# A change to a kernel

A Trainium2 kernel in raw Bass. Each change is traced through the code before it is run; then its result is given, and at the end why.

## The inputs

From the reference program:

~~~python
D_MODEL = 2048
BATCH = 1
SEQ = 256
DEPTH = 2
N_MIXERS = 2
N_RET_LAYERS = (DEPTH + 1) // 2
N_POOL_LAYERS = DEPTH // 2
EPS = 1e-6
N_RET_HEADS = 8
RET_QK_DIM = D_MODEL
RET_V_DIM = 2 * D_MODEL
RET_HEAD_QK = RET_QK_DIM // N_RET_HEADS
RET_HEAD_V = RET_V_DIM // N_RET_HEADS
RET_GATE_DIM = RET_V_DIM
RET_IN_COLS = 2 * RET_QK_DIM + RET_V_DIM + RET_GATE_DIM
RET_CHUNK = 128
ROPE_BASE = 10000.0
POOL_WIDTH = 2 * D_MODEL
POOL_WINDOWS = (2, 4, 8, 16)
POOL_GROUPS = len(POOL_WINDOWS)
POOL_GROUP_DIM = POOL_WIDTH // POOL_GROUPS
DEPTH_2 = 1
CHUNK = 64
PLE_DIM = 256
DN_HEADS = 16
DN_HEAD_DIM = 128
DN_WIDTH = DN_HEADS * DN_HEAD_DIM
SHORT_CONV = 4
CONV_CH = D_MODEL
CONV_KERNEL = 31
N_BRANCHES = 2
IN_SIZES = (3 * DN_WIDTH,
            DN_WIDTH,
            DN_HEADS,
            DN_HEADS,
            2 * CONV_CH,
            CONV_CH,
            N_BRANCHES * D_MODEL)
IN_COLS = sum(IN_SIZES)
_drawn_inputs = setup_inputs
def setup_inputs(seed=0):
    out = dict(first_inputs(seed))
    for name, value in second_inputs(seed + 1).items():
        if name != "x":
            out[name + "_2"] = value
    return out
def setup_inputs(seed=0):
    import zlib
    import numpy as np
    out = dict(_drawn_inputs(seed))
    spreads = {}
    factors = {'pool_b_grp': 8.0, 'b_gate_2': 8.0, 'b_dw_2': 3.751, 'ln_g_2': 2.978, 'ln_b_2': 8.0}
    for name, (base, spread) in spreads.items():
        noise = np.random.default_rng([zlib.crc32(name.encode()), seed]).standard_normal(out[name].shape)
        drawn = base * np.exp(spread * noise) if base else spread * noise
        out[name] = __import__('jax').numpy.asarray(drawn.astype(out[name].dtype))
    for name, factor in factors.items():
        out[name] = (out[name] * factor).astype(out[name].dtype)
    return out
~~~

## The kernel

This version passes the check below. Parts that the changes do not touch are left out, as marked.

~~~python
from contextlib import ExitStack
import concourse.bass as bass
import numpy as np
from concourse import mybir
F32 = mybir.dt.float32
F32R = mybir.dt.float32r
ALU = mybir.AluOpType
ACT = mybir.ActivationFunctionType
AX = mybir.AxisListType
P = 128
SEQ = 256
NT = SEQ // P
DM = 2048
EPS = 1e-6
NB = 512
QT = NB // P
KPC = 2
RING = 4
K16 = DM // (KPC * P)
K32 = 2 * K16
# ... lines 21 to 24 left out
POOL_WINDOWS = (2, 4, 8, 16)
# ... lines 26 to 29 left out
TAPS = 4
LONG = 31
BLK = 32
ROWS = BLK // 4
LV = 34
# ... lines 35 to 40 stand in the diff
D_PER, D_N = 4 * K16, 4
G_PER, G_N = 5 * K16, 4
Y_PER, Y_N = 2 * K16, 4
O_PER, O_N = 2 * K16, 2
E_PER = RING
E_REAL = 2
BLANK = E_PER - E_REAL
R_AT = 0
# ... lines 49 to 55 stand in the diff
O_AT = Y_AT + Y_PER * Y_N
E_AT = O_AT + O_PER * O_N
PG_AT = E_AT + E_PER
CHUNKS = PG_AT + O_PER * O_N
# ... lines 60 to 64 left out
SCALED = 2 * (LONG // 5)
WARM = 16
PAD = POOL_WINDOWS[-2]
ADD_AT = (9, 17)
# ... lines 69 to 74 stand in the diff
        return j % 6 // 2, j // 6 * 2 + j % 2
    return j // 4 % 3, 4 + j % 4
C_RN = 0
C_GN = C_RN + 16
# ... lines 79 to 88 left out
T_N1, T_R, T_N2, T_P, T_N3, T_D, T_Y, T_X3 = 0, 4, 12, 16, 24, 28, 32, 36
M_N1, M_N2, M_FN, M_N3, M_POST, M_PLE = range(6)
def build(nc, dram):
    with ExitStack() as outer:
        sem_of = {}
        def sem(name):
            if name not in sem_of:
                sem_of[name] = outer.enter_context(nc.semaphore(name))
            return sem_of[name]
        def sb(stack, name, shape, dt=F32):
            return stack.enter_context(nc.sbuf_tensor(name, shape, dt))
# ... lines 100 to 102 left out
        whi = sb(outer, "whi", [P, RING, KPC, NB], F32R)
        wlo = sb(outer, "wlo", [P, RING, KPC, NB], F32R)
        H = sb(outer, "H", [P, NT, DM])
        aHL = sb(outer, "aHL", [P, 16, 2, SEQ], F32R)
        aH, aL = aHL[:, :, 0], aHL[:, :, 1]
# ... lines 108 to 110 left out
        part = sb(outer, "part", [P, 6, NT, 4])
# ... lines 112 to 114 left out
        both = sb(outer, "both", [P, NT])
# ... lines 116 to 118 left out
        PS = outer.enter_context(nc.psum_tensor("PS", [P, 8, NB], F32))
# ... lines 120 to 122 left out
        with ExitStack() as s:
            oH = sb(s, "oH", [P, 32, SEQ], F32R)
            oL = sb(s, "oL", [P, 32, SEQ], F32R)
# ... lines 126 to 152 left out
                mH = sb(r, "mH", [P, 8, SEQ], F32R)
                mL = sb(r, "mL", [P, 8, SEQ], F32R)
                rrow = sb(r, "rrow", [P, SEQ])
# ... lines 156 to 161 stand in the diff
            flat_qkT = qkT[:].rearrange("p a h n -> p (a h) n")
        with ExitStack() as s:
            oaH = sb(s, "oaH", [P, 16, SEQ], F32R)
            oaL = sb(s, "oaL", [P, 16, SEQ], F32R)
            with ExitStack() as r:
# ... lines 167 to 209 left out
                with ExitStack() as b:
                    pEh = sb(b, "pEh", [P, NT, SEQ], F32R)
                    pEl = sb(b, "pEl", [P, NT, SEQ], F32R)
                oD_turned = sb(r, "oD_turned", [P, QT, SEQ])
                with ExitStack() as b:
                    pE = sb(b, "pE", [P, NT, SEQ])
                eE = sb(r, "eE", [P, E_REAL, NT, NB])
# ... lines 217 to 259 left out
        raw_in = [sem(f"raw_in{n}") for n in range(RING)]
        hi_done = sem("hi_done")
        lo_done = sem("lo_done")
        multiplied = sem("multiplied")
        t_ps, t_hi, t_lo = sem("t_ps"), sem("t_hi"), sem("t_lo")
# ... lines 265 to 268 left out
        h_out = sem("h_out")
        stored = sem("stored")
        rope_t, rope_done, qkT_ps, qkT_sb, sT_ps, sT_sb, v_sb, o_ps = (
            sem(n) for n in "rope_t rope_done qkT_ps qkT_sb sT_ps sT_sb v_sb o_ps".split())
        bst_done, rrs_done, on_sb, z_sb, oz_sb = (
            sem(n) for n in "bst_done rrs_done on_sb z_sb oz_sb".split())
        pu_lo, pu_sb, pool_step, rrow_in, pz_sb, mix_hi, mix_lo, pb_in, mz_add, mz_sb, pb_used = (
# ... lines 276 to 281 stand in the diff
        piece_ps, high_sb, sum_sb, conv0_sb, conv_tap, kqv_sb, dt_sub, dt_sb, sq_sb, sqn_sb, en_sb, gk_sb = (
            sem(n) for n in "piece_ps high_sb sum_sb conv0_sb conv_tap kqv_sb dt_sub dt_sb sq_sb sqn_sb en_sb gk_sb".split())
        scratch_out, dt_in, xn_in, u_in = (sem(n) for n in "scratch_out dt_in xn_in u_in".split())
        ee_sb, e_out = (sem(n) for n in "ee_sb e_out".split())
# ... lines 286 to 325 left out
        def pieces(y):
            return (slice(2, 4), slice(0, 1), slice(1, 2)) if y == 2 else (slice(0, 2), slice(2, 3), slice(3, 4))
        def steps_before(i, b):
            return sum(2 * (g + 5) for g in range(i)) + b * (i + 5)
        def heads(bank):
            return PS[:, bank:bank + 2].rearrange("p t (h n) -> p t h n", h=HG)
        def even_blocks(v):
            return v.rearrange("p t (b two m) -> p (t b) two m", two=2, m=BLK)[:, :, 0]
        def flat(v):
# ... lines 335 to 340 stand in the diff
        def _(sp):
            x = dram["x"].rearrange("(t p) n -> p t n", p=P)
            def chunk(q, s):
                sp.wait_ge(lo_done, q * RING + (s + 1))
                sp.dma_start(raw[:, s].rearrange("p k n -> p (k n)"), dram["stream"][q * RING + s]).then_inc(raw_in[s], 16)
            def piece(u):
                sp.dma_start(xT[:, 4 * u:4 * u + 4], dram["xT"][:, 4 * u:4 * u + 4]).then_inc(x_in[u], 16)
            def masks(lo, hi):
                sp.dma_start(dmask[:, lo:hi], dram["dmask"][:, lo:hi]).then_inc(mask_in, 16)
            piece(0)
            sp.dma_start(cols[:], dram["cols"]).then_inc(cols_in, 16)
# ... lines 352 to 354 left out
            for j in range(RING, 6 * RING):
                chunk(j // RING, j % RING)
                if j in (5, 7):
                    piece((j - 1) // 2)
                if 8 <= j < 12:
                    u = j - 8
                    sp.dma_start(H[:, :, u * NB:(u + 1) * NB], x[:, :, u * NB:(u + 1) * NB]).then_inc(x_in[4], 16)
                if j == 12:
                    sp.dma_start(rot[:], dram["rot"]).then_inc(rot_in, 16)
                if j == 13:
# ... lines 365 to 373 stand in the diff
                for s in range(E_REAL, E_PER):
                    sp.wait_ge(lo_done, q * RING + (s + 1))
                    sp.sem_inc(raw_in[s], 16)
            projection(EA_AT // RING)
            for i in range(2):
                for s in range(RING):
                    chunk(D_AT // RING + i, s)
            def decays_in(i):
                for t in range(NT):
                    rows = cum_rows[t:t + 1, bass.ds(i * HG, HG)].rearrange("a h n -> a (h n)")
                    sp.dma_start(dT[:, t].rearrange("p h n -> p (h n)"),
                                 rows.to_broadcast([P, NB])).then_inc(dt_in, 16)
            def delta_dma(i, first):
                q = i * (D_PER // RING) + (D_AT // RING + 2)
                for j in range(D_PER):
                    chunk(q + j // RING, j % RING)
                    if not first and j == 0:
                        sp.wait_ge(qk_sb, i)
                        decays_in(i)
                    if first and j == 11:
                        sp.wait_ge(cum_sb, 3)
                        sp.dma_start(cum_rows.rearrange("t h n -> (t h) n"), cumT[:]).then_inc(scratch_out, 16)
                        sp.wait_ge(scratch_out, 16)
                    if j == 12:
                        sp.wait_ge(sqn_sb, i * 2 + 1)
                        sp.dma_start(xi[:], dram["eye"]).then_inc(xn_in, 16)
                    if j == 13:
                        sp.wait_ge(a_sb, i + 1)
# ... lines 402 to 405 left out
                    if j == 14:
                        sp.wait_ge(scratch_out, i * 128 + 80)
# ... lines 408 to 410 left out
                    if j == LV - 7:
                        sp.wait_ge(inv_done, i + 1)
# ... lines 413 to 438 left out
        def _(pool):
# ... lines 440 to 487 left out
            def inverse(i):
                x = xn.rearrange("p (r c) -> p r c", c=BLK)
                pool.wait_ge(xn_in, i * 80 + 80)
                for n in range(BLK - 1):
                    rows, width = n // 4 + 1, BLK - 1 - n
                    at = i * (2 * BLK - 2) + 2 * n
# ... lines 494 to 543 left out
        def _(act):
            def split_hi(q, j, blank=0):
                s = j % RING
                act.wait_ge(raw_in[s], q * 16 + 16 * (j // RING + 1))
                act.wait_ge(multiplied, q * RING + (j + 1))
                nc.scalar.copy(whi[:, s], raw[:, s]).then_inc(hi_done, 1 + blank)
            def projection_hi(q, j):
                if j < E_REAL:
                    split_hi(q, RING + j, BLANK if j == E_REAL - 1 else 0)
            def t_split_hi(use, dst, kt, scale, bank=6, turned=None):
                for c in range(QT):
                    act.wait_ge(t_ps, use * 2 + (c // 2 + 1))
                    piece = half(bank, c) if turned is None else turned[:, c]
                    to = dst[:, bass.ds(kt + c, 1), :].rearrange("p a n -> p (a n)")
# ... lines 558 to 568 left out
            def quarter(v, b):
                return v[:, :, b * NB:(b + 1) * NB]
# ... lines 571 to 619 left out
            for b in range(4):
# ... lines 621 to 627 left out
                act.wait_ge(h_out, 2 + b + 1)
                squares(M_N2, b, quarter(H, b), junk[:, 0])
            def group(i, first):
                q = i * (P_PER // RING) + P_AT // RING
                for j in range(P_PER):
# ... lines 633 to 637 left out
                    if j in (7, 15):
# ... lines 639 to 643 left out
                        nc.scalar.copy(pU[:, b, :, PAD:], wide(b)[:, :, SEQ:]).then_inc(pu_lo, 1)
                    if j + 1 in SPLIT_AT:
                        b = SPLIT_AT.index(j + 1)
                        act.wait_ge(t_lo, (T_P + 2 * i) * QT)
                        act.wait_ge(pool_step, steps_before(i, b + 1))
                        nc.scalar.copy(mH[:, b * QT:(b + 1) * QT], pU[:, b, :, PAD:]).then_inc(mix_hi, 1)
                    if j in (23, 31):
                        done(act, q, j)
# ... lines 652 to 655 left out
            def group_tail(i, w):
                t_split_hi(i * 2 + (T_P + w), oH, i * 8 + 4 * w, lambda c: i * 8 + (C_PS + 4 * w + c),
                           turned=mz_turned[:, w])
# ... lines 659 to 680 stand in the diff
                done(act, q, u)
                nc.scalar.copy(to, PS[:, 2 * u:2 * u + 2]).then_inc(sem_to, 1)
            qe = EA_AT // RING
            split_hi(qe, RING)
            projected(qe, 0, eE[:, 0], ee_sb)
            norm3(0)
            split_hi(qe, RING + 1)
            projected(qe, 1, eE[:, 1], ee_sb)
            split_hi(qe, RING + 2)
            norm3(1)
            split_hi(qe, RING + 3)
# ... lines 692 to 700 left out
            act.sem_inc(zb_sb, 1)
# ... lines 702 to 704 left out
            def delta_late(i, n):
# ... lines 706 to 713 left out
                if n == LV + 2:
# ... lines 715 to 720 left out
                    nc.scalar.copy(iU[:].rearrange("p t h n -> p (t h n)"), PS[:, 6:8].rearrange("p b n -> p (b n)")).then_inc(iu_sb, 1)
# ... lines 722 to 856 left out
            def gate_b(b):
                act.wait_ge(gate_add, b + (G_N + 1))
                to = (sg, sg1)[b % 2]
# ... lines 860 to 914 left out
            def placed(u):
                done(act, qe, u)
                bank = 4 - 2 * u
# ... lines 918 to 950 left out
        def _(dve):
            def split_lo(q, j, blank=0):
                s = j % RING
                dve.wait_ge(hi_done, q * RING + (j + 1))
                nc.vector.tensor_tensor(wlo[:, s], raw[:, s], whi[:, s].bitcast(F32),
                                        ALU.subtract).then_inc(lo_done, 1 + blank)
            def projection_lo(q, j):
                if j < E_REAL:
                    split_lo(q, RING + j, BLANK if j == E_REAL - 1 else 0)
            def turn(src, to, steps):
# ... lines 961 to 973 left out
            def t_split_lo(use, hi, lo, kt, scale, bank=6, turned=None, tiles=range(QT)):
                for c in tiles:
# ... lines 976 to 978 left out
                    to = lo[:, bass.ds(kt + c, 1), :].rearrange("p a n -> p (a n)")
# ... lines 980 to 987 left out
            def quarter(v, b):
                return v[:, :, b * NB:(b + 1) * NB]
# ... lines 990 to 1118 left out
            def group_tail(i, w):
                t_split_lo(i * 2 + (T_P + w), oH, oL, i * 8 + 4 * w, lambda c: i * 8 + (C_PS + 4 * w + c),
                           turned=mz_turned[:, w])
            def after_group(i, j, each):
                n = 16 // each
                w, m = divmod(j, n)
                if j == n:
                    group_tail(i, 0)
                if j == (2 * n if n > 4 else 9):
                    group_tail(i, 1)
                if w < 2:
                    if m == 0:
                        dve.wait_ge(mz_sb, i * 2 + (w + 1))
                    ins = turn(pZ[:, :, w * NB:(w + 1) * NB], mz_turned[:, w], range(each * m, each * (m + 1)))
                    if m == n - 1:
                        ins.then_inc(t_ps, 2)
            def window_sum(i, b, n):
                at, early = steps_before(i, b) + n, POOL_WINDOWS[i] - 1
# ... lines 1137 to 1151 left out
                else:
# ... lines 1153 to 1155 left out
                    nc.vector.scalar_tensor_tensor(out=u[:, :, early:], in0=u[:, :, early:], scalar=float(-POOL_WINDOWS[i]),
                                                   in1=v[:, :, PAD + early:], op0=ALU.mult, op1=ALU.add).then_inc(pool_step, 1)
                    dve.wait_ge(pool_step, at + 1)
                    nc.vector.tensor_tensor(u[:, :, 0:early], own_size, v[:, :, PAD:PAD + early], ALU.add).then_inc(pool_step, 1)
            def group(i, first):
                q = i * (P_PER // RING) + P_AT // RING
                for j in range(P_PER):
# ... lines 1163 to 1167 left out
                    for b in range(2):
                        if j == ADD_AT[b]:
                            dve.wait_ge(pu_lo, i * 2 + (b + 1))
                            u = pU[:, b, :, PAD:]
                            nc.vector.tensor_tensor(u, wide(b)[:, :, 0:SEQ], u, ALU.add).then_inc(pu_sb, 1)
                        if j in SUM_AT[b][:i + 3]:
                            window_sum(i, b, SUM_AT[b].index(j))
                        if j == SPLIT_AT[b]:
                            dve.wait_ge(mix_hi, i * 2 + (b + 1))
                            nc.vector.tensor_tensor(mL[:, b * QT:(b + 1) * QT], pU[:, b, :, PAD:],
                                                    mH[:, b * QT:(b + 1) * QT].bitcast(F32),
                                                    ALU.subtract).then_inc(mix_lo, 1)
                    if j in (35, 39):
# ... lines 1181 to 1185 left out
                        for t in range(NT):
                            ins = nc.vector.scalar_tensor_tensor(out=mz[:, t], in0=PS[:, 2 * w + t],
                                                                 scalar=cols[:, bass.ds(i * NT + (C_WIN + t), 1)],
                                                                 in1=pB[:, w * NB:(w + 1) * NB], op0=ALU.mult,
                                                                 op1=ALU.add)
                        ins.then_inc(mz_add, 1)
                        dve.wait_ge(pz_sb, i * 2 + (w + 1))
                        dve.wait_ge(mz_add, i * 2 + (w + 1))
                        gate = pZ[:, :, w * NB:(w + 1) * NB]
                        nc.vector.tensor_tensor(gate, mz[:], gate, ALU.mult).then_inc(mz_sb, 1)
                dve.sem_inc(pb_used, 1)
# ... lines 1197 to 1217 stand in the diff
                else:
                    dve.wait_ge(h_out, 2 + 4 + 4)
# ... lines 1220 to 1225 stand in the diff
            row_total(M_N3)
            dve.wait_ge(row_sum, M_N3 + 1)
            dve.wait_ge(fn_t, 1)
            dve.wait_ge(row_ms, M_FN + 1)
            nc.vector.scalar_tensor_tensor(out=ms[:, M_N3], in0=ssq[:, M_N3], scalar=1.0 / DM, in1=ms[:, M_N3],
                                           op0=ALU.mult, op1=ALU.add).then_inc(row_ms, 1)
            dve.wait_ge(row_rstd, M_N3 + 1)
            def scaled(u):
                for t in range(NT):
                    nc.vector.tensor_scalar(XS[:, t, u * NB:(u + 1) * NB], H[:, t, u * NB:(u + 1) * NB], both[:, t:t + 1],
# ... lines 1236 to 1245 left out
            nc.vector.tensor_copy(quarter(H, 3), quarter(XS, 3)).then_inc(fn_t2, 1)
# ... lines 1247 to 1252 left out
            def add_bias(bank, to, n):
# ... lines 1254 to 1258 left out
                nc.vector.tensor_tensor(to[:], PS[:, bank:bank + 2],
                                        (bg1 if second else bg)[:, None, :].to_broadcast([P, NT, NB]),
                                        ALU.add).then_inc(gate_add, 1)
            def bias_decays():
                dve.wait_ge(ba_ps, 2)
                nc.vector.tensor_tensor(ad[:], PS[:, 5, 0:64].rearrange("p (t n) -> p t n", t=NT)[:, :, DN_HEADS:],
                                        dtb[:, None, :].to_broadcast([P, NT, DN_HEADS]), ALU.add).then_inc(ad_sb, 1)
# ... lines 1266 to 1336 left out
            def conv(i, y, k):
                at = (1, 0, 2)[y] * 16 * TAPS
# ... lines 1339 to 1455 left out
            def tap(i, k):
# ... lines 1457 to 1462 left out
                for c in range(QT):
# ... lines 1464 to 1468 left out
                    to = yl[:, c] if k < LONG - 1 else uT[:, i * QT + c]
# ... lines 1470 to 1477 left out
            def group_sum(i):
                dve.wait_ge(long_tap[QT - 1], own_taps(i + 1, 0))
                to = mean if i else rln
# ... lines 1481 to 1727 left out
        def _(pe):
            mm = nc.tensor.matmul
            def chunk_a(q, j, kt, hi, lo, bank, last, first=False, blank=0):
                s = j % RING
                if first:
                    pe.wait_ge(small_lo, 1)
                else:
                    pe.wait_ge(lo_done, q * RING + (RING + j + 1))
                for k in range(KPC):
                    if first and k:
                        pe.wait_ge(lo_done, RING + 1)
                    for t in range(NT):
                        out, tok = PS[:, bank + t], slice(t * P, (t + 1) * P)
                        mm(out, hi[:, kt + k, tok], whi[:, s, k], start=kt + k == 0, stop=False)
                        mm(out, hi[:, kt + k, tok], wlo[:, s, k], start=False, stop=False)
                        ins = mm(out, lo[:, kt + k, tok], whi[:, s, k], start=False, stop=last and k == KPC - 1)
                ins.then_inc(multiplied, 1 + blank)
            def chunk_half(q, j, kt, hi, lo, bank, t, last):
                s = j % RING
                pe.wait_ge(lo_done, q * RING + (RING + j + 1))
                out, tok = PS[:, bank + t], slice(t * P, (t + 1) * P)
# ... lines 1749 to 1766 left out
            def chunk_d(q, j, kt, order, ready):
                s = j % RING
                pe.wait_ge(lo_done, q * RING + (RING + j + 1))
                first, last = kt == 0, kt == (K16 - 1) * KPC
                for n, c in enumerate(order if first or last else [slice(0, QT)]):
                    if first:
                        pe.wait_ge(*ready[n])
                    tiles = range(c.start, c.stop)
# ... lines 1775 to 1791 left out
            def quarter(v, b):
                return v[:, :, b * NB:(b + 1) * NB]
# ... lines 1794 to 1803 left out
            def head(i, first):
                q = i * (R_PER // RING) + R_AT // RING
                for j in range(R_PER):
# ... lines 1807 to 1812 left out
                    if first and j == 18:
                        pe.wait_ge(rope_done, 2)
                        pe.wait_ge(t_lo, T_R * QT)
                        for e in range(4):
                            for t in range(NT):
                                at = (e % 2) * SEQ + t * P
# ... lines 1819 to 1828 left out
                    if j == (23 if first else 19):
# ... lines 1830 to 1835 left out
                        ins.then_inc(o_ps, 1)
# ... lines 1837 to 1839 left out
            for b in range(4):
                q = (RO_AT + b * K32) // RING
                pe.wait_ge(h_out, b + 1)
                for j in range(K32):
                    if b == 0 and j == K32 - 2:
                        pe.wait_ge(t_lo, (T_R + R_N) * QT)
                    chunk_a(q, j, j * KPC, oH, oL, 2 * (b % 2), j == K32 - 1)
            def group(i, first):
                q = i * (P_PER // RING) + P_AT // RING
                for j in range(4 * K16):
# ... lines 1850 to 1853 left out
                    if j == K16 and not first:
                        pe.wait_ge(mz_add, i * 2)
                    if b >= 2 and j % K16 == 0:
                        pe.wait_ge(pu_sb, i * 2 + (b - 1))
                    if first and j == 6:
                        pe.wait_ge(t_lo, (T_N2 + 4) * QT)
                    if b < 2:
                        chunk_w(q, j, (j % K16) * KPC, b, j % K16 == K16 - 1)
                    else:
                        chunk_a(q, j, (j % K16) * KPC, aH, aL, 2 * b, j % K16 == K16 - 1)
                    if first and j == 1:
                        pe.wait_ge(h_out, 2 + 4)
                        pe.wait_ge(t_lo, (T_N2 + 3) * QT)
                        transpose_tiles(quarter(H, 3), 0)
                for w in range(2):
                    for k in range(4):
                        if not w and k % 2 == 0:
                            pe.wait_ge(mix_lo, i * 2 + (k // 2 + 1))
                        chunk_a(q, 4 * K16 + 4 * w + k, k * KPC, mH, mL, 2 * w, k == 3)
            group(0, True)
# ... lines 1874 to 1888 stand in the diff
            pe.wait_ge(small_lo, 2)
            for u in range(E_REAL):
                pe.wait_ge(h_out, 4 + 5 + u)
                chunk_a(qe, u, 0, pEh, pEl, 2 * u, True, blank=BLANK if u == E_REAL - 1 else 0)
            norm3(0)
            def by_head(bank, lhsT, rhs, tiles=range(NT), rows=slice(0, P), at=0, width=P):
                for n, t in enumerate(tiles):
                    for h in range(HG):
                        ins = mm(PS[rows, bank + n, h * P + at:h * P + at + width], lhsT(t, h), rhs(t, h), start=h == 0,
                                 stop=True, skip_group_check=True)
                return ins
            def turn(bank, src):
# ... lines 1901 to 2026 left out
            def gated(i, first):
                q = i * (G_PER // RING) + G_AT // RING
                for j in range(G_PER):
                    b, k, last = j // K16, (j % K16) * KPC, j % K16 == K16 - 1
# ... lines 2031 to 2066 left out
            for j in range(8 * K16):
                b, k, last = j // K16, (j % K16) * KPC, j % K16 == K16 - 1
# ... lines 2069 to 2091 left out
                if j == LN_VAR:
                    pe.wait_ge(part_sb, PARTS + 6)
                    for n in range(4):
                        part = (ln_tmp[1] if n // 2 else sq_acc)[:, (n % 2) * SEQ:(n % 2 + 1) * SEQ]
# ... lines 2096 to 2164 left out
def chunks(w, columns):
    out = []
    for c in columns:
        block = np.concatenate([w[:, a:b] for a, b in c], axis=1) if isinstance(c, tuple) else w[:, c:c + NB]
        out.append(block.reshape(-1, KPC, P, NB).transpose(0, 2, 1, 3).reshape(-1, P, KPC * NB))
    return out
def stream(a):
    qk, v = RET_QK, 2 * DM
    w, out = a["ret_w_in"][0], []
    for h in range(RET_HEADS):
        parts = [chunks(w, [c])[0] for c in (((h * qk, (h + 1) * qk), (DM + h * qk, DM + (h + 1) * qk)), v + h * NB,
                                             v + RET_V + h * NB)]
        if h == 0:
            out += [np.stack([parts[b][k] for b, k in map(first_head, range(R_PER))])]
        else:
            out += parts
    whole = range(0, DM, NB)
    out += chunks(a["ret_w_out"][0], whole)
    w = a["pool_w_in"][0]
# ... lines 2184 to 2190 stand in the diff
    w = a["w_in_2"][0]
    z_a, glu = 3 * DM, 4 * DM + 2 * DN_HEADS
    z_b, gate = glu + 2 * DM, glu + 3 * DM
    for n in whole:
        out += chunks(w, [DM + n, n, 2 * DM + n, z_a + n])
    for n in whole:
        out += chunks(w, [glu + n, glu + DM + n, z_b + n, gate + n]) + chunks(a["w_br_a_2"][0], [n])
    out += chunks(w, [gate + DM + n for n in whole]) + chunks(a["w_br_b_2"][0], whole)
    out += chunks(a["w_out_2"][0], whole) + [projection[E_REAL:], blank] + chunks(a["w_ple_gate_2"][0], whole)
    return np.concatenate(out)
# ... lines 2201 to 2226 left out
def kernel(**inputs):
# ... lines 2228 to 2230 left out
    arrays, dram = {}, {}
    for name, a in arrays_of(inputs).items():
        arrays[f"in_{name}"] = a
        dram[name] = nc.dram_tensor(f"in_{name}", a.shape, mybir.dt.from_np(a.dtype), kind="ExternalInput").ap()
    dram["out"] = nc.dram_tensor("out_0", (SEQ, DM), F32, kind="ExternalOutput").ap()
# ... lines 2236 to 2238 left out
~~~

## The check

Each version is built for the chip and then run in the instruction-level simulator with its race detector on. The run must end, and the outputs must be finite and agree with the reference within bounds. A version can fail by a data race, a semaphore race, a deadlock, NaN or inf, wrong values, a read of memory that it has not written, or a refusal by the build. The simulator fills memory that was never written with NaN and refuses most reads of bytes that still belong to an earlier tile. The race detector takes semaphore waits and drains, with what follows from them, as order. Queue order serves between TensorE's matmuls and transposes, except in the row-tile case below; on another engine it does not order a compute instruction's write after an earlier compute instruction's read, whatever the distance. It also counts as data races, when nothing orders them, two engines on one PSUM bank and 32-partition quadrant, reads included; two matmuls from different row tiles of one tiling mode into one bank and quadrant; and two Pool instructions in which different Q7 cores both read or both write the same 16 partitions, the cores being counted from each operand's start partition. A wait on an engine's compute instruction covers its earlier compute instructions. Most reads of SBUF or PSUM bytes last written under another tensor's name are refused, padding included.

## Change 1, to the kernel above

~~~diff
--- before.py
+++ after.py
@@ -35,6 +35,35 @@
 TRI, REC = 5, 5
 M1, TU, M2, UP, FIN = range(1, TRI + 1)
 VN0, ST, R1, VN1, O1 = range(1, REC + 1)
+SUMS = ("11", "T1", "T3", "T2", "22", "21", "T4")
+SUM_BANK = {"11": 4, "T1": 5, "T3": 7, "T2": 6, "22": 2, "21": 0, "T4": 1}
+PLACES = ("11", "12", "21", "22")
+PLACE_AFTER = {"11": "12", "12": "22", "22": "21", "21": "11"}
+JOIN = 6
+def pool_out():
+    plain = lambda b, ks: [(b, k) for k in ks]
+    first = plain(0, range(2, 14)) + plain(1, range(2, 6))
+    mixed = plain(0, (14, 15)) + plain(1, range(6, 10))
+    out = list(first)
+    for n, w in enumerate(SUMS):
+        out += [(0, w)] + mixed[n:n + 1]
+    out += plain(1, range(10, 16))
+    turn = len(out)
+    out += plain(2, range(6, 11))
+    mixed = iter(plain(2, range(11, 16)) + plain(3, range(6, 11)))
+    for g, spaced in ((1, (0, 1, 2, 6)), (2, (0, 1, 2, 6)), (3, (0, 2))):
+        for n, w in enumerate(SUMS):
+            out += [(g, w)] + ([next(mixed)] if n in spaced else [])
+    out += plain(3, range(11, 16))
+    return out, turn
+PO_PLAN, PO_TURN = pool_out()
+PO_QUADS = ((0, 0), (1, 0), (1, 1), (1, 2))
+PO_LAST = [max(x for x, (g, w) in enumerate(PO_PLAN) if w == "T4" and PO_QUADS[g][0] == pair) for pair in range(2)]
+def pool_place(g, w):
+    at = w
+    for _ in range(g):
+        at = PLACE_AFTER[at]
+    return PLACES.index(at)
 R_PER, R_N = 3 * K16, RET_HEADS
 RO_PER, RO_N = 2 * K32, 2
 P_PER, P_N = 4 * K16 + 2 * (GDIM // (KPC * P)), GROUPS
@@ -49,7 +78,7 @@
 RO_AT = R_AT + R_PER * R_N
 P_AT = RO_AT + RO_PER * RO_N
 PO_AT = P_AT + P_PER * P_N
-EA_AT = PO_AT + RO_PER * RO_N
+EA_AT = PO_AT + len(PO_PLAN)
 D_AT = EA_AT + E_PER
 G_AT = D_AT + D_PER * D_N
 Y_AT = G_AT + G_PER * G_N
@@ -69,6 +98,8 @@
 SUM_AT = ((11, 13, 15, 18, 19, 20), (21, 23, 24, 25, 26, 27))
 SPLIT_AT = (22, 29)
 O_TURNS = {0: range(0, 2), 2: range(2, 6), 3: range(6, 8), 5: range(8, 12), 6: range(12, 16)}
+MIX_AT = ((10, 11, 12), (22, 24, 26), (36, 37, 39))
+MIX_HI_AT = (11, 25, 38)
 NORM1_AT = {0: 2, 1: 3, 4: 4, 5: 5, 6: 6, 7: 7}
 def first_head(j):
     if j < 12:
@@ -156,6 +187,7 @@
             with ExitStack() as r:
                 row = sb(r, "row", [P, DM])
                 junk = sb(r, "junk", [P, 2, NT, NB])
+                quad = sb(r, "quad", [P, 4, KPC, NB])
             o_turned = by_channel(roped[:].rearrange("p t a h n -> p (t a h n)"))
             h_turned = by_channel(junk[:, 1].rearrange("p t n -> p (t n)"))
             flat_roped = roped[:].rearrange("p t a h n -> p t (a h n)")
@@ -276,6 +308,14 @@
             sem(n) for n in ("pu_lo pu_sb pool_step rrow_in pz_sb mix_hi mix_lo pb_in mz_add mz_sb "
                              "pb_used").split())
         row_in = sem("row_in")
+        quad_in = [v_sb, qkT_sb, sT_sb, rrs_done]
+        quad_in_0 = [2 * R_N, R_N, 3 * R_N, 2 * R_N]
+        quad_add, quad_add_0 = oz_sb, R_N
+        mix_sb, mix_sb_0 = on_sb, R_N * NT
+        mix_sb_hi, mix_sb_hi_0 = z_sb, R_N
+        mix_sb_lo, mix_sb_lo_0 = o_ps, R_N
+        p1_sb, p1_sb_0 = rope_done, 2 * R_N
+        joined, joined_0 = bst_done, 2 * NT * R_N
         ba_in, small_hi, small_lo, ba_ps, beta_sb, ad_sb, ea_sb, sp_a, gl_sb, cum_sb = (
             sem(n) for n in ("ba_in small_hi small_lo ba_ps beta_sb ad_sb ea_sb sp_a gl_sb "
                              "cum_sb").split())
@@ -335,6 +375,17 @@
             return v[:].rearrange("p t h n -> p t (h n)")
         def scalar_of(v, i, t, h):
             return v[:, t, bass.ds(i * HG + h, 1)]
+        def mixing(n):
+            return [(eE if n == 2 else junk)[:, v].rearrange("p t n -> p (t n)").rearrange("p (a n) -> p a n", n=SEQ)
+                    for v in range(2)]
+        def loaded(eng, g, w):
+            m = pool_place(g, w)
+            loads = sum(pool_place(n, v) == m for n in range(g + 1) for v in PLACES)
+            eng.wait_ge(quad_in[m], quad_in_0[m] + 16 * loads)
+        def quad_at(g, w):
+            return quad[:, pool_place(g, {"T1": "11", "T2": "11", "T4": "11", "T3": "12"}.get(w, w))]
+        def added(g, w):
+            return quad_add_0 + 4 * g + ("T1", "T3", "T2", "T4").index(w) + 1
         def done(eng, q, j):
             eng.wait_ge(multiplied, q * RING + (RING + j + 1))
         @block.sync
@@ -365,9 +416,29 @@
                     sp.dma_start(con[:], dram["con"]).then_inc(con_in, 16)
                 if j in (14, 16, 18, 20):
                     masks(j - 14, j - 12)
-            with sp.Fori(6, EA_AT // RING) as i:
+            with sp.Fori(6, PO_AT // RING) as i:
                 for s in range(RING):
                     chunk(i, s)
+            def quad_load(g, w):
+                m = pool_place(g, w)
+                row = dram["stream"][PO_AT + PO_PLAN.index((g, SUMS[PLACES.index(w)]))]
+                sp.dma_start(quad[:, m].rearrange("p k n -> p (k n)"), row).then_inc(quad_in[m], 16)
+            q = PO_AT // RING
+            for x, (g, w) in enumerate(PO_PLAN):
+                if w in SUMS:
+                    sp.wait_ge(lo_done, q * RING + (x + 1))
+                    sp.sem_inc(raw_in[x % RING], 16)
+                else:
+                    chunk(q + x // RING, x % RING)
+                if x == 17:
+                    sp.wait_ge(t_lo, (T_P + 8) * QT)
+                    for v in PLACES:
+                        quad_load(0, v)
+                if x >= RING:
+                    g, w = PO_PLAN[x - RING]
+                    if w in ("T3", "22", "21", "T4") and g + 1 < len(PO_QUADS):
+                        sp.wait_ge(lo_done, q * RING + (RING + x - RING + 1))
+                        quad_load(g + 1, {"T3": "11", "22": "12", "21": "22", "T4": "21"}[w])
             def projection(q):
                 for s in range(E_REAL):
                     chunk(q, s)
@@ -659,22 +730,52 @@
             group(0, True)
             for i in range(1, P_N):
                 group(i, False)
-            for b in range(4):
-                q = (PO_AT + b * K32) // RING
-                for j in range(K32):
-                    if b == 3 and j >= K32 - E_PER:
-                        projection_hi(EA_AT // RING - 1, j + E_PER - K32)
-                    else:
-                        split_hi(q, j + RING)
-                    if b == 0 and j in (4, 9):
-                        group_tail(P_N - 1, j // 5)
-                    if b == 1 and j == 5:
-                        act.wait_ge(row_in, 32)
-                        nc.scalar.copy(pEh[:], pE[:]).then_inc(small_hi, 1)
+            def quad_hi(q, x, g, w):
+                if w in PLACES:
+                    loaded(act, g, w)
+                else:
+                    act.wait_ge(quad_add, added(g, w))
+                act.wait_ge(multiplied, q * RING + (x + 1))
+                nc.scalar.copy(whi[:, x % RING], quad_at(g, w)).then_inc(hi_done, 1)
+            def mixed_hi(n):
+                act.wait_ge(mix_sb, mix_sb_0 + n * 5 + 5)
+                nc.scalar.copy(aH[:, 4 * n:4 * n + 4], mixing(n)[1]).then_inc(mix_sb_hi, 1)
+            def norm_squares(b):
                 act.wait_ge(h_out, 2 + 4 + b + 1)
                 squares(M_FN, b, quarter(H, b), junk[:, 0])
+            def scaled_squares(b):
                 act.wait_ge(fn_t2, b + 1)
                 squares(M_N3, b, quarter(H if b < 3 else XS, b), junk[:, 1])
+            q = PO_AT // RING
+            for x in range(len(PO_PLAN)):
+                y = x + RING
+                if y >= len(PO_PLAN):
+                    projection_hi(EA_AT // RING - 1, y - len(PO_PLAN))
+                elif PO_PLAN[y][1] in SUMS:
+                    quad_hi(q, y, *PO_PLAN[y])
+                else:
+                    split_hi(q, y)
+                if x in (4, 9):
+                    group_tail(P_N - 1, x // 5)
+                if x in MIX_HI_AT:
+                    mixed_hi(MIX_HI_AT.index(x))
+                if x == 20:
+                    act.wait_ge(row_in, 32)
+                    nc.scalar.copy(pEh[:], pE[:]).then_inc(small_hi, 1)
+                if x in PO_LAST:
+                    done(act, q, x)
+                    if x == PO_LAST[1]:
+                        act.wait_ge(joined, joined_0 + JOIN)
+                        act.wait_ge(mix_sb_lo, mix_sb_lo_0 + 3)
+                    nc.scalar.copy(eE[:, 1, 0], PS[:, 4]).then_inc(p1_sb, 1)
+                for n, b in ((PO_LAST[0] + 4, 0), (PO_TURN + 1, 1), (PO_LAST[1] + 4, 2)):
+                    if x == n:
+                        norm_squares(b)
+                    if x == n + 2:
+                        scaled_squares(b)
+            scaled_squares(2)
+            norm_squares(3)
+            scaled_squares(3)
             def norm3(u):
                 t_split_hi(T_N3 + u, aH, 4 * u, lambda c: C_PRE + 4 * u + c, 6 - 2 * (u % 2))
             def projected(q, u, to, sem_to):
@@ -1197,21 +1298,72 @@
             group(0, True)
             for i in range(1, P_N):
                 group(i, False)
-            for b in range(4):
-                q = (PO_AT + b * K32) // RING
-                for j in range(K32):
-                    if b == 3 and j >= K32 - E_PER:
-                        projection_lo(EA_AT // RING - 1, j + E_PER - K32)
-                    else:
-                        split_lo(q, j + RING)
-                    if b == 0:
-                        after_group(P_N - 1, j, 4)
-                    if b == 1 and j == 7:
-                        dve.wait_ge(small_hi, 2)
-                        nc.vector.tensor_tensor(pEl[:], pE[:], pEh[:].bitcast(F32), ALU.subtract).then_inc(small_lo, 1)
-                done(dve, q, K32 - 1)
+            def quad_sum(g, to, v, w):
+                loaded(dve, g, v)
+                nc.vector.tensor_tensor(quad_at(g, to), quad_at(g, to), quad_at(g, v), ALU.add).then_inc(quad_add, 1)
+            def quad_lo(q, x, g, w):
+                s = x % RING
+                dve.wait_ge(hi_done, q * RING + (x + 1))
+                nc.vector.tensor_tensor(wlo[:, s], quad_at(g, w), whi[:, s].bitcast(F32), ALU.subtract).then_inc(lo_done, 1)
+                if w == "11":
+                    quad_sum(g, "11", "12", "T1")
+                if w == "T1":
+                    dve.wait_ge(quad_add, added(g, "T1"))
+                    quad_sum(g, "12", "22", "T3")
+                    quad_sum(g, "11", "22", "T2")
+                if w == "T2":
+                    quad_sum(g, "11", "21", "T4")
+            def mixed_lo(n, step):
+                whole, part = mixing(n)
+                early, late = slice(0, P), slice(P, SEQ)
+                at = mix_sb_0 + n * 5
+                if step == 0:
+                    if n == 0:
+                        done(dve, q, 0)
+                    nc.vector.tensor_tensor(whole, oH[:, 4 * n:4 * n + 4].bitcast(F32), oL[:, 4 * n:4 * n + 4].bitcast(F32),
+                                            ALU.add).then_inc(mix_sb, 1)
+                if step == 1:
+                    dve.wait_ge(mix_sb, at + 1)
+                    def tiles(v):
+                        return v.rearrange("p (k n) -> p k n", k=KPC)
+                    a11, a12, a21, a22 = whole[:, 0:2, early], whole[:, 2:4, early], whole[:, 0:2, late], whole[:, 2:4, late]
+                    nc.vector.tensor_tensor(tiles(part[:, 0]), a22, a21, ALU.subtract).then_inc(mix_sb, 1)
+                    nc.vector.tensor_tensor(tiles(part[:, 2]), a11, a21, ALU.subtract).then_inc(mix_sb, 1)
+                    dve.wait_ge(mix_sb, at + 2)
+                    nc.vector.scalar_tensor_tensor(out=tiles(part[:, 1]), in0=tiles(part[:, 0]), scalar=-1.0, in1=a11,
+                                                   op0=ALU.mult, op1=ALU.subtract).then_inc(mix_sb, 1)
+                    dve.wait_ge(mix_sb, at + 4)
+                    nc.vector.tensor_tensor(tiles(part[:, 3]), a12, tiles(part[:, 1]), ALU.add).then_inc(mix_sb, 1)
+                if step == 2:
+                    dve.wait_ge(mix_sb_hi, mix_sb_hi_0 + n + 1)
+                    nc.vector.tensor_tensor(aL[:, 4 * n:4 * n + 4], part, aH[:, 4 * n:4 * n + 4].bitcast(F32),
+                                            ALU.subtract).then_inc(mix_sb_lo, 1)
+            def join_products(pair, step):
+                at = joined_0 + JOIN * pair
+                b, both_u = 2 * pair, eE[:, 1]
+                if step == 0:
+                    done(dve, q, PO_LAST[pair])
+                    dve.wait_ge(p1_sb, p1_sb_0 + pair + 1)
+                    nc.vector.tensor_tensor(quarter(H, b)[:, 0], PS[:, 4], quarter(H, b)[:, 0], ALU.add).then_inc(joined, 1)
+                if step == 1:
+                    nc.vector.tensor_tensor(both_u[:, 0], PS[:, 6], both_u[:, 0], ALU.add).then_inc(joined, 1)
+                    dve.wait_ge(joined, at + 2)
+                    nc.vector.tensor_tensor(both_u[:, 1], PS[:, 7], both_u[:, 0], ALU.add).then_inc(joined, 1)
+                if step == 2:
+                    dve.wait_ge(joined, at + 3)
+                    nc.vector.tensor_tensor(quarter(H, b)[:, 1], quarter(H, b)[:, 1], both_u[:, 1], ALU.add).then_inc(joined, 1)
+                    dve.wait_ge(joined, at + 4)
+                    added_up(b)
+                if step == 3:
+                    nc.vector.tensor_tensor(both_u, PS[:, 5][:, None, :].to_broadcast([P, NT, NB]), both_u,
+                                            ALU.add).then_inc(joined, 1)
+                if step == 4:
+                    dve.wait_ge(joined, at + 5)
+                    nc.vector.tensor_tensor(quarter(H, b + 1), quarter(H, b + 1), both_u, ALU.subtract).then_inc(joined, 1)
+            def added_up(b):
                 nc.vector.tensor_tensor(quarter(H, b), PS[:, 2 * (b % 2):2 * (b % 2) + 2], quarter(H, b),
                                         ALU.add).then_inc(h_out, 1)
+            def by_final_norm(b):
                 dve.wait_ge(row_in, 32)
                 if b < 3:
                     dve.wait_ge(row_sq[M_FN], NT * (b + 1))
@@ -1220,6 +1372,40 @@
                 nc.vector.tensor_tensor(quarter(H if b < 3 else XS, b), quarter(H, b),
                                         row[:, b * NB:(b + 1) * NB][:, None, :].to_broadcast([P, NT, NB]),
                                         ALU.mult).then_inc(fn_t2, 1)
+            q = PO_AT // RING
+            for x in range(len(PO_PLAN)):
+                y = x + RING
+                if y >= len(PO_PLAN):
+                    projection_lo(EA_AT // RING - 1, y - len(PO_PLAN))
+                elif PO_PLAN[y][1] in SUMS:
+                    quad_lo(q, y, *PO_PLAN[y])
+                else:
+                    split_lo(q, y)
+                if x <= 9:
+                    after_group(P_N - 1, x, 4)
+                for n, at in enumerate(MIX_AT):
+                    if x in at:
+                        mixed_lo(n, at.index(x))
+                if x == 21:
+                    dve.wait_ge(small_hi, 2)
+                    nc.vector.tensor_tensor(pEl[:], pE[:], pEh[:].bitcast(F32), ALU.subtract).then_inc(small_lo, 1)
+                for pair, last in enumerate(PO_LAST):
+                    if last <= x < last + 5:
+                        join_products(pair, x - last)
+                if x == PO_LAST[0] + 5:
+                    by_final_norm(0)
+                if x == PO_TURN - 1:
+                    done(dve, q, x)
+                    dve.wait_ge(joined, joined_0 + JOIN)
+                    added_up(1)
+                if x == PO_TURN + 2:
+                    by_final_norm(1)
+                if x == PO_LAST[1] + 5:
+                    by_final_norm(2)
+            done(dve, q, len(PO_PLAN) - 1)
+            dve.wait_ge(joined, joined_0 + 2 * JOIN)
+            added_up(3)
+            by_final_norm(3)
             row_total(M_FN)
             dve.wait_ge(row_sum, M_FN + 1)
             nc.vector.tensor_scalar(ms[:, M_N3], ssq[:, M_FN], EPS / DM, EPS * EPS, ALU.mult, ALU.add).then_inc(fn_t, 1)
@@ -1874,15 +2060,56 @@
             for i in range(1, P_N):
                 group(i, False)
             pe.wait_ge(pz_sb, P_N * 2)
-            for b in range(4):
-                q = (PO_AT + b * K32) // RING
-                if b < 2:
-                    pe.wait_ge(mz_add, P_N * 2 - 1 + b)
-                pe.wait_ge(h_out, 4 + b + 1)
-                for j in range(K32):
-                    if b == 0 and j == K32 - 2:
-                        pe.wait_ge(t_lo, (T_P + 8) * QT)
-                    chunk_a(q, j, j * KPC, oH, oL, 2 * (b % 2), j == K32 - 1)
+            def pool_banks(x):
+                g, w = PO_PLAN[x]
+                if w in SUMS:
+                    return PO_QUADS[g][0], (SUM_BANK[w],)
+                return g // 2, (2 * (g % 2), 2 * (g % 2) + 1)
+            def outer(x, bank):
+                pair = pool_banks(x)[0]
+                uses = [n for n in range(len(PO_PLAN)) if pool_banks(n)[0] == pair and bank in pool_banks(n)[1]]
+                return x == uses[0], x == uses[-1]
+            q = PO_AT // RING
+            for x, (g, w) in enumerate(PO_PLAN):
+                s = x % RING
+                pair, banks = pool_banks(x)
+                for bank in banks:
+                    if outer(x, bank)[0]:
+                        if bank >= 4:
+                            if pair:
+                                pe.wait_ge(joined, joined_0 + 5)
+                        else:
+                            b = 2 * pair + bank // 2
+                            if not pair:
+                                pe.wait_ge(mz_add, P_N * 2 - 1 + b)
+                            pe.wait_ge(h_out, 4 + b + 1)
+                if w in (12, 14) and g == 0:
+                    pe.wait_ge(t_lo, (T_P + 7 + (w == 14)) * QT)
+                pe.wait_ge(lo_done, q * RING + (RING + x + 1))
+                if w in SUMS:
+                    bank, n = banks[0], PO_QUADS[g][1]
+                    begin, end = outer(x, bank)
+                    if w in ("T1", "T2", "T3", "22"):
+                        pe.wait_ge(mix_sb_lo, mix_sb_lo_0 + n + 1)
+                    for k in range(KPC):
+                        if w in ("11", "21", "T4"):
+                            tile, tok = 4 * n + k + (0 if w == "11" else KPC), slice(P if w == "T4" else 0, SEQ if w == "T4" else P)
+                            hi, lo = oH[:, tile, tok], oL[:, tile, tok]
+                        else:
+                            tile, tok = 4 * n + ("T1", "T2", "T3", "22").index(w), slice(k * P, (k + 1) * P)
+                            hi, lo = aH[:, tile, tok], aL[:, tile, tok]
+                        mm(PS[:, bank], hi, whi[:, s, k], start=begin and k == 0, stop=False)
+                        mm(PS[:, bank], hi, wlo[:, s, k], start=False, stop=False)
+                        ins = mm(PS[:, bank], lo, whi[:, s, k], start=False, stop=end and k == KPC - 1)
+                else:
+                    for k in range(KPC):
+                        for t, bank in enumerate(banks):
+                            begin, end = outer(x, bank)
+                            tile, tok = w * KPC + k, slice(t * P, (t + 1) * P)
+                            mm(PS[:, bank], oH[:, tile, tok], whi[:, s, k], start=begin and k == 0, stop=False)
+                            mm(PS[:, bank], oH[:, tile, tok], wlo[:, s, k], start=False, stop=False)
+                            ins = mm(PS[:, bank], oL[:, tile, tok], whi[:, s, k], start=False, stop=end and k == KPC - 1)
+                ins.then_inc(multiplied, 1)
             def norm3(u):
                 spread(T_N3, u, XS, rows_sb, NT * (u + 1))
             qe = EA_AT // RING
@@ -2184,7 +2411,17 @@
     for g in range(GROUPS):
         u, z = g * GDIM, 2 * DM + g * GDIM
         out += chunks(w, [u, u + NB, z, z + NB]) + chunks(a["pool_w_grp"][0][g], [0, NB])
-    out += chunks(a["pool_w_out"][0], whole)
+    parts = chunks(a["pool_w_out"][0], whole)
+    for g, w in PO_PLAN:
+        if w not in SUMS:
+            out += [parts[g][w:w + 1]]
+        elif SUMS.index(w) < len(PLACES):
+            pair, n = PO_QUADS[g]
+            row, column = PLACES[SUMS.index(w)]
+            k = 2 * n + int(row) - 1
+            out += [parts[2 * pair + int(column) - 1][k:k + 1]]
+        else:
+            out += [np.zeros_like(parts[0][0:1])]
     projection = np.concatenate(chunks(a["w_ple_proj_2"][0], whole))
     blank = np.zeros((BLANK,) + projection.shape[1:], projection.dtype)
     out += [projection[:E_REAL], blank]
~~~

### Trace

1. Hunks in order:
- Plan tables (SUMS, PO_PLAN, PO_LAST, pool_place).
- EA_AT now uses len(PO_PLAN).
- MIX_AT and MIX_HI_AT.
- New SBUF tile quad [P,4,2,512] (16384 bytes per partition).
- Reused semaphores with offsets: quad_in, quad_add, mix_sb, mix_sb_hi, mix_sb_lo, p1_sb, joined.
- Helpers mixing, loaded, quad_at, added.
- SP: loop to PO_AT, the plan loop, quad_load.
- ScalarE: quad_hi, mixed_hi, a copy of bank 4 to eE[:,1,0], squares at new places.
- VectorE: quad_sum, quad_lo, mixed_lo, join_products, added_up, by_final_norm.
- TensorE: plan loop over banks 0-7.
- Host: reordered pool_w_out rows and zero rows.

2. Plan by hand. Jobs 0-15 are plain. Group 0 puts "11" at 16, T1 18, T3 20, T2 22, "22" 24, "21" 26, T4 28. Plain jobs run 29-34 and PO_TURN = 35. Group 1 starts at 40 (T1 42, T3 44, T2 46, "22" 47, "21" 48, T4 49), group 2 at 51, group 3 at 62 with T4 at 70. Plain jobs 71-75 end it. The length is 76, a multiple of RING = 4, and PO_LAST = [28, 70]. Plain chunks number 14+14+10+10 = 48, and 28 sums make 76.

3. Is the algebra right? The left operands are a22-a21 (T1), a21-a22-a11 (T2), a11-a21 (T3) and a12+a21-a22-a11 ("22"). The right operands are B11+B12, B11+B12+B22, B12+B22, B22, and T4 = B11+B12+B22+B21. With P1 = a11·B11, P1 + T2 + T3 = (a21-a22)B11 - a22(B12+B22). Adding a22·T4 from bank 1 gives a21·B11 + a22·B21. Adding the T1 product instead gives -(a21·B12 + a22·B22), which step 4 subtracts. For the upper right, -(P1+T2+T1) plus bank 2 gives a11·B12 + a12·B22. Upper left is bank 4 plus bank 0. Values hold.

4. Do host rows match the loads? `PO_PLAN.index((g, SUMS[PLACES.index(w)]))` on SP and `PLACES[SUMS.index(w)]` on the host are inverse. Chunk k = 2n+row-1 pairs with oH tiles 4n..4n+3. Consistent.

5. Can SP deadlock? At x = 17 it has waited for lo_done of job 13, which VectorE splits in trip 9. It then waits `t_lo, (T_P + 8) * QT`, whose producer group_tail 1 runs in that same trip, after the split. ScalarE needs quad only in trip 12 (job 16). Mixed operands: VectorE steps 0 and 1 fall in trips 10 and 11, ScalarE's copy in 11, step 2 in 12; VectorE's job 16 needs ScalarE trip 12, which follows that copy. No cycle appears.

6. Are next-group loads early? "11" of g+1 lands where "12" of g was, after lo_done of T3; "12" lands on old "22" after "22"; "22" lands on old "21" after "21"; "21" lands on old "11" after T4. lo_done at those jobs covers the earlier VectorE sums, and each split waited for ScalarE through hi_done. The DMA side closes.

7. PSUM: job 35 opens banks 0 and 1 again, with h_out 7 from added_up(0) in trip 30. Bank 2 reopens at job 47 with h_out 8 from trip 34. Banks 4-7 reopen at 40 and later with `joined_0 + 5`, after the bank 5 read in trip 31. The ScalarE read of bank 4 precedes VectorE's by `p1_sb`. One pair gives joined 1+2+1+1+1 = 6 = JOIN. These hold.

8. junk and eE: squares into junk begin in trip 32 behind h_out 7, after the mixing(1) work of trips 22-26. mixing(2) uses eE in trips 36-39, after the first join, and the second bank-4 copy waits for mix_sb_lo + 3. Closed.

9. The in-place sums on quad. Trip 12 on VectorE, job 16, g = 0, w = "11": `dve.wait_ge(hi_done, ...)`, then `tensor_tensor(wlo[:, s], quad_at(g, w), whi...)` reads quad place 0 and increments lo_done. Immediately `quad_sum(g, "11", "12", "T1")` runs: `loaded(dve, g, v)` waits for place 1's DMA, and the addition writes `quad_at(g, to)`, place 0 again. Does any wait lie between the read and the write that reports that read finished? hi_done was met before the read. quad_in[1] is a DMA completion issued at SP x = 17, also independent of the read. There is no wait on lo_done on this engine here, and no drain. The race detector does not take VectorE's queue as ordering a write after an earlier read.

10. Is it covered indirectly? ScalarE or TensorE could carry lo_done of job 16 back only through a later VectorE wait; the sum is the very next instruction. For g = 1 the "12" load sits at place 2, issued after lo_done of job 24, far before job 40's read. No path either.

11. The same shape recurs. After T1's split (job 18) the wait `quad_add, added(g, "T1")` covers the T1 addition made in trip 12, not the split just issued in trip 14; the second quad_sum writes place 0, which that split reads. The intervening T3 addition writes place 1 and is not waited for. After T2's split the T4 sum again writes place 0. By contrast the T3 sum's write of place 1, last read by the T1 addition, is closed by that quad_add wait.

12. join_products keeps such waits: step 3 rewrites both_u after `joined, at + 4`, which covers step 2's read. mixed_lo step 1 writes disjoint part slices with waits for its reads. The quad path lacks an equivalent. Space for quad and the starting counts of reused semaphores depend on omitted lines.

13. Weighing: arithmetic, progress and PSUM order hold on the printed lines. The split-then-sum pair on quad place 0 is unordered on every schedule, first at job 16, before any output exists. The forecast is a data race between VectorE's read of quad for wlo and its in-place addition to the same bytes. The residual doubt is whether the detector sees some order not printed.

Verdict before the run: it fails with a data race (chance of passing: 12 in 100).

### Result

The version passed the check. It also gave the right result on a Trainium2 chip.

## Why change 1 passed

A near version failed with a data race:

~~~text
PsumBankConflict: PSUM bank conflict (core 0): DVE READ(PS) and the earlier Activation READ(PS) both use PSUM bank 4, partitions 0-31, and nothing orders them: the earlier instruction is Activation instruction #639 and engine DVE is only synchronized with Activation instructions through #638.
Prior Instruction I-3272 : ACT TensorCopy wait:S[multiplied]>=449 out=[dt.float32@eE_set+1024:[[2048, 128], [1, 512]]] in=[dt.float32@PS_set+2048:[[4096, 128], [1, 512]]]  update:S[rope_done]++1
[cut]
~~~

From that version to this one:

~~~diff
--- before.py
+++ after.py
@@ -1344,7 +1344,7 @@
                 if step == 0:
                     done(dve, q, PO_LAST[pair])
+                    dve.wait_ge(p1_sb, p1_sb_0 + pair + 1)
                     nc.vector.tensor_tensor(quarter(H, b)[:, 0], PS[:, 4], quarter(H, b)[:, 0], ALU.add).then_inc(joined, 1)
                 if step == 1:
-                    dve.wait_ge(p1_sb, p1_sb_0 + pair + 1)
                     nc.vector.tensor_tensor(both_u[:, 0], PS[:, 6], both_u[:, 0], ALU.add).then_inc(joined, 1)
                     dve.wait_ge(joined, at + 2)
~~~

The easiest place to break is bank 4, which ScalarE and VectorE both read after each pair of products. ScalarE runs `nc.scalar.copy(eE[:, 1, 0], PS[:, 4]).then_inc(p1_sb, 1)`. VectorE's step 0 adds `PS[:, 4]` into `quarter(H, b)`. `done(dve, q, PO_LAST[pair])` only orders VectorE behind the matmuls. `dve.wait_ge(p1_sb, p1_sb_0 + pair + 1)` before the addition orders it behind the copy.

The near version had that wait in step 1. Its message names I-3272, waiting on `multiplied` >= 449 and incrementing `rope_done`, the semaphore behind `p1_sb`. The stated check and the PSUM page both count two engines reading one bank and quadrant as a conflict.

Later reuse is closed too: `pe.wait_ge(joined, joined_0 + 5)` follows every read of banks 4 to 7, and the six increments per pair equal `JOIN`.

The in-place quad sums have no printed completion wait after the split's read, yet pass. Likely the detector keeps an engine's latest read of the bytes, here the sum's own; no message shows this. For the chip, the Trainium skill's PSUM page calls the VectorE queue strict FIFO, and the chip run was right.

The trace in hindsight. The forecast was wrong. Step 9, repeated in 11 and 13, took `quad_sum` after the `wlo` split as a race that the check would very probably report: step 13 calls the pair "unordered on every schedule" and leaves 12 in 100 for a pass. It correctly found no completion wait, but applied the stated write-after-read rule without weighing that `quad_at(g, to)` is also an input of the sum. The printed code shows that each uncovered case, before T1, T2 and T4, has this in-place form. It does not prove why the checker accepts it, and the stated rule read literally points the other way, so that explanation stays likely.

Step 10 also misplaced a load: for g = 1, "12" maps to "22", index 3 of `PLACES`, not place 2. This changes no order.

Step 7 did reach the real risk and its line, the `p1_sb` wait before VectorE's read of bank 4, and should have carried more weight. The passing version contains the sums named as a fault; the check reported none.

To carry over. When a change has two engines read the same PSUM bank and 32-partition quadrant, check that waits or drains order the later reader behind the earlier read itself (here the wait on `p1_sb`), not only behind the matmuls that both read. Treat an in-place VectorE update right after a VectorE read of the same bytes as a doubtful finding, not a certain one.
